# A change to a kernel

A Trainium2 kernel in Tile. Each change is traced through the code before it is run; then its result is given, and at the end why.

## The inputs

From the reference program:

~~~python
D_MODEL = 1024
BATCH = 1
SEQ = 256
DEPTH = 1
GLA_HEADS = 4
GLA_DK = D_MODEL // 2 // GLA_HEADS
GLA_DV = D_MODEL // GLA_HEADS
GLA_LOWRANK = 16
GLA_TAU = 16.0
GLA_CHUNK = 64
FNET_GROUPS = 4
FNET_GW = D_MODEL // 8
MEM_LEN = 256
MEM_HEADS = 4
MEM_HD = D_MODEL // 8
N_BRANCH = 3
N_EXPERTS = 32
TOP_K = 4
D_FF = D_MODEL
SWIGLU_LIMIT = 7.0
SWIGLU_ALPHA = 1.702
MOE_BLOCK = 256
LN_EPS = 1e-5
RMS_EPS = 1e-6
DN_ALPHA = (2.0 * DEPTH) ** 0.25
DN_BETA = (8.0 * DEPTH) ** -0.25
QK_W = GLA_HEADS * GLA_DK
V_W = GLA_HEADS * GLA_DV
R_W = V_W
FN_W = FNET_GROUPS * FNET_GW
MQ_W = MEM_HEADS * MEM_HD
GATE_W = N_BRANCH * D_MODEL
IN_SIZES = (QK_W, QK_W, V_W, R_W, GLA_LOWRANK, GLA_LOWRANK, FN_W, MQ_W, GATE_W)
IN_WIDTH = sum(IN_SIZES)
kernel_name = "hybrid_gla_fnet_memxattn_moe_encoder"
~~~

The reference program's inputs, by name, type and shape:

~~~text
x: float32 [1, 256, 1024]
mem: float32 [1, 256, 1024]
ln_in_g: float32 [1024]
ln_in_b: float32 [1024]
ln_mem_g: float32 [1024]
ln_mem_b: float32 [1024]
w_in: float32 [1, 1024, 7200]
b_in: float32 [1, 7200]
w_decay_f: float32 [1, 16, 512]
b_decay_f: float32 [1, 512]
w_decay_b: float32 [1, 16, 512]
b_decay_b: float32 [1, 512]
gla_norm_g: float32 [1, 256]
w_br_gla: float32 [1, 1024, 1024]
w_br_fnet: float32 [1, 512, 1024]
w_br_mem: float32 [1, 512, 1024]
w_mem_kv: float32 [1, 1024, 1024]
w_out: float32 [1, 1024, 1024]
b_out: float32 [1, 1024]
ln1_g: float32 [1, 1024]
ln1_b: float32 [1, 1024]
w_router: float32 [1, 1024, 32]
b_router: float32 [1, 32]
w_gu: float32 [1, 32, 1024, 2048]
b_gu: float32 [1, 32, 2048]
w_down: float32 [1, 32, 1024, 1024]
b_down: float32 [1, 32, 1024]
ln2_g: float32 [1, 1024]
ln2_b: float32 [1, 1024]
~~~

## The kernel

This version passes the check below. Parts that the changes do not touch are left out, as marked.

~~~python
import math
from contextlib import ExitStack
import numpy as np
import concourse.bass as bass
import concourse.tile as tile
from concourse import mybir
from concourse._compat import with_exitstack
F32 = mybir.dt.float32
F32R = mybir.dt.float32r
U32 = mybir.dt.uint32
AF = mybir.ActivationFunctionType
ALU = mybir.AluOpType
AX = mybir.AxisListType
PSUM = bass.MemoryType.PSUM
D = 1024
S = 256
H = 4
NE = 32
ALPHA = 2.0 ** 0.25
LN_EPS = 1e-5
RMS_EPS = 1e-6
QSCALE = 128.0 ** -0.5
def shape_constants():
# ... lines 24 to 27 left out
    before = (i[:, None] < i[None, :]) * 1.0
    ones = np.ones((128, 128))
    rows = np.tile(np.eye(NE), (4, 1))
# ... lines 31 to 39 left out
    pos = np.concatenate([cpos[0], cpos[1], spos[0], spos[1]], 1)
    return {"c_keep": keep.astype(np.float32), "c_mix": mix.astype(np.float32), "c_pos": pos.astype(np.float32)}
class Ctx:
    pass
class Rstd:
    def __init__(self, K, v, eps, n):
        sm = K.small
        self.K, self.n = K, n
        self.ve = sm.tile([128, 8], F32, name="ve", tag="sm")[:, :n]
        self.y = sm.tile([128, 8], F32, name="rsy", tag="sm")[:, :n]
        K.nc.vector.tensor_scalar(self.ve, v, eps, None, ALU.add)
        K.nc.gpsimd.tensor_tensor(self.y, self.ve, K.mhalf[:, :n], ALU.pow)
    def end(self):
        nc, ve, y = self.K.nc, self.ve, self.y
        t = self.K.small.tile([128, 8], F32, name="rst", tag="sm")[:, :self.n]
        if self.n == 1:
            nc.vector.scalar_tensor_tensor(t, y, ve, y, ALU.mult, ALU.mult)
        else:
            nc.vector.tensor_tensor(t, y, y, ALU.mult)
            nc.vector.tensor_tensor(t, t, ve, ALU.mult)
        nc.vector.tensor_scalar(t, t, -0.5, 1.5, ALU.mult, ALU.add)
        nc.vector.tensor_tensor(y, y, t, ALU.mult)
        return y
def rstd(K, v, eps, n):
    return Rstd(K, v, eps, n).end()
def ln_stats(K, x):
    nc, sm = K.nc, K.small
    st = sm.tile([128, 2, 6], F32, name="bst", tag="st")
    for j in range(2):
        nc.vector.bn_stats(st[:, j], x[:, j * 512:(j + 1) * 512])
    mv = sm.tile([128, 2], F32, name="bmv", tag="mv")
    nc.vector.bn_aggr(mv, st)
    return mv
def ln_apply(K, x, mv, r, g, b, out, cut=D):
    nc = K.nc
    if cut < D:
        c = slice(cut, D)
        t = K.small.tile([128, 8], F32, name="nmr", tag="sm")[:, 0:1]
        nc.vector.scalar_tensor_tensor(t, mv[:, 0:1], -1.0, r, ALU.mult, ALU.mult)
# ... lines 79 to 81 left out
    if cut:
        c = slice(0, cut)
        nc.vector.scalar_tensor_tensor(out[:, c], x[:, c], mv[:, 0:1], g[:, c], ALU.subtract, ALU.mult)
        nc.vector.scalar_tensor_tensor(out[:, c], out[:, c], r, b[:, c], ALU.mult, ALU.add)
def layer_norm(K, x, g, b, out):
    mv = ln_stats(K, x)
    ln_apply(K, x, mv, rstd(K, mv[:, 1:2], LN_EPS, 1), g, b, out, 768)
def split(K, src, hi, lo):
    K.nc.scalar.activation(hi, src, AF.Copy)
    K.nc.vector.tensor_tensor(lo, src, hi.bitcast(F32), ALU.subtract)
class Split:
    def __init__(self, hi, lo):
        self.hi, self.lo = hi, lo
    def at(self, k, sl=slice(0, S)):
        return self.hi[k // 4][:, k % 4, sl], self.lo[k // 4][:, k % 4, sl]
def transpose_split(K, x, tau, T, j):
    nc = K.nc
    ps = K.ps.tile([128, 4, 128], F32, name="tps", tag="ms")
    for c in range(4):
        nc.tensor.transpose(ps[:, c], x[:, (j * 4 + c) * 128:(j * 4 + c + 1) * 128], K.ident)
    sl = slice(tau * 128, tau * 128 + 128)
    split(K, ps, T.hi[j][:, :, sl], T.lo[j][:, :, sl])
def mm3(K, out, w, x, first, last):
    nc = K.nc
    (wh, wl), (xh, xl) = w, x
    nc.tensor.matmul(out, wh, xh, start=first, stop=False)
    nc.tensor.matmul(out, wh, xl, start=False, stop=False)
    nc.tensor.matmul(out, wl, xh, start=False, stop=last)
def load_w(K, W, c0, n, kn, eng=None):
    w = K.wraw.tile([128, 2048], F32, name="wraw", tag="wraw")[:, :kn * n].rearrange("p (k n) -> p k n", k=kn)
    (eng or K.nc.sync).dma_start(w, W[:, c0:c0 + n].rearrange("(k p) n -> p k n", p=128))
    return w
def split_w(K, w):
    m, n = w.shape[1:]
    parts = []
    for name in ("whi", "wlo"):
        t = K.wspl.tile([128, 1024], F32R, name=name, tag=name)[:, :m * n]
        parts.append(t.rearrange("p (m n) -> p m n", m=m))
    split(K, w, *parts)
    return parts
class Background:
    def __init__(self, wait):
        self.todo, self.debt = [], -wait
    def add(self, gen):
        self.todo.append(gen)
    def step(self):
        while self.todo:
            try:
                return next(self.todo[0])
            except StopIteration:
                self.todo.pop(0)
        return None
    def tick(self, us):
        self.debt = min(self.debt + us, 4.0)
        while self.debt > 0:
            c = self.step()
            if c is None:
                return
            self.debt -= c
    def finish(self, gen):
        while gen in self.todo:
            self.step()
@with_exitstack
def mixer(ctx: ExitStack, K, A):
    tc, nc = K.tc, K.nc
    pool = lambda name, bufs: ctx.enter_context(tc.tile_pool(name=name, bufs=bufs))
    P = {n: pool(n, bufs) for n, bufs in (("o", 4), ("wraw", 3), ("n", 2), ("m", 4), ("mone", 1), ("wspl", 4), ("g", 2))}
    K.pool, K.wraw, K.wspl, one = P, P["wraw"], P["wspl"], P["mone"]
    K.ps = ctx.enter_context(tc.tile_pool(name="mps", bufs=4, space=PSUM))
    bg = Background(K.WAIT)
    TICK = K.TICK
    def at(name, shape=(4, S), dt=F32, tag="m"):
        return K.pool[tag].tile([128, *shape], dt, name=name, tag="a")
    def split_tiles(name, n, tag):
        return Split(*[[at(f"{name}{part}{j}", dt=F32R, tag=tag) for j in range(n)] for part in "hl"])
    def late(ap, src):
        nc.sync.dma_start(ap, src)
    def load_bc(name, ap, tag):
        t = at(name, (D,), tag=tag)
        late(t, ap[None, :].broadcast_to([128, D]))
        return t
    w_in, b_in = A["w_in"][0], A["b_in"][0]
    hs = K.h1
    nc.scalar.preload_act_table_set("natural_log_exp_and_others")
    first = K.early.tile([128, 4, D], F32, name="first", tag="ring0")
# ... lines 167 to 174 left out
    cm = one.tile([128, 384], F32, name="cm")
    chan, amask = cm[:, 0:128], [cm[:, 128:256], cm[:, 256:384]]
    brow = one.tile([64, 128], F32, name="brow")
    bT = one.tile([128, 64], F32, name="bT")
    blr = one.tile([32, 1], F32, name="blr")
    lrT = one.tile([33, S], F32, name="lrT")
    nc.gpsimd.memset(brow, 0.0)
    nc.gpsimd.memset(lrT[32:33], 1.0)
    hTt = K.early.tile([128, 4, 4, S], F32R, name="hT", tag="ring3")
    hT = Split([hTt[:, 0], hTt[:, 1]], [hTt[:, 2], hTt[:, 3]])
    part = K.early.tile([128, 4, D], F32, name="parts", tag="ring2")
    part2 = K.early.tile([128, 4, D], F32, name="parts2", tag="ring4")
    part3 = K.early.tile([128, 4, D], F32, name="parts3", tag="ring5")
    def at_part(i, shape=(4, S), part=part):
        names = "abc"[:len(shape)]
        return part[:, i].rearrange(f"p ({' '.join(names)}) -> p {' '.join(names)}", **dict(zip(names[1:], shape[1:])))
    for ap, src in ((blr, b_in[3072:3104].rearrange("(p c) -> p c", c=1)),
                    (brow[0:24], b_in[0:3072].rearrange("(c p) -> c p", p=128)),
# ... lines 193 to 195 left out
        nc.scalar.dma_start(ap, src)
    half = [slice(0, 512), slice(512, 768), slice(768, D)]
    V, act, gp = nc.vector, nc.scalar, nc.gpsimd
    with tc.manual_schedule(engines={mybir.EngineType.DVE, mybir.EngineType.PE, mybir.EngineType.Activation}):
        idle = K.ps.tile([128, 128], F32, name="idle", tag="ms")
# ... lines 201 to 207 left out
        for tau, r in enumerate((r0, r1)):
            rs_[tau] = r.end()
            c = half[2]
            t = K.small.tile([128, 8], F32, name="nmr", tag="sm")[:, 0:1]
# ... lines 212 to 217 left out
        for tau in range(2):
            c = half[0]
            V.scalar_tensor_tensor(hs[tau][:, c], hs[tau][:, c], rs_[tau], b[:, c], ALU.mult, ALU.add)
        for tau in range(2):
# ... lines 222 to 231 left out
    gla = K.early.tile([128, 4, D], F32, name="gla", tag="ring0")
# ... lines 233 to 237 left out
    def project_T(W, c0, nch, X, kn, evac, first=None):
        m = 16 // kn
        for u in range(0, nch, m):
            wu = first[u // m] if first else load_w(K, W, c0 + u * 128, m * 128, kn)
            for pr in range(0, m, 2):
                w = wu[:, :, pr * 128:pr * 128 + 256]
                ps = K.ps.tile([128, 2, S], F32, name="pj", tag="pj")
# ... lines 245 to 251 left out
    def project_tok(W, c0, X, evac, last=False, eng=None):
        ws = [load_w(K, W, c0 + half * 256, 256, 8) for half in range(2)]
        ps = [K.ps.tile([128, 2, 256], F32, name="pj", tag="pj") for _ in range(2)]
        def run(tau, half, parts):
            sl = slice(tau * 128, tau * 128 + 128)
            for k in range(8):
                hi, lo = parts[k // 4]
                mm3(K, ps[tau][:, half], X.at(k, sl), (hi[:, k % 4], lo[:, k % 4]), k == 0, k == 7)
        allp = []
        for half in range(2):
            parts = [split_w(K, ws[half][:, i * 4:i * 4 + 4]) for i in range(2)]
            allp.append(parts)
            run(0, half, parts)
            bg.tick(TICK)
            if not last:
                run(1, half, parts)
                bg.tick(TICK)
        if last:
            K.order = tc.manual_schedule(engines={mybir.EngineType.DVE, mybir.EngineType.PE})
            K.order.__enter__()
        evac(0, ps[0].rearrange("p c n -> p (c n)"))
# ... lines 273 to 276 left out
    ps = K.ps.tile([128, 2, S], F32, name="pj", tag="pj")
# ... lines 278 to 281 left out
    psb = K.ps.tile([128, 64], F32, name="psb", tag="ms")
# ... lines 283 to 286 left out
    for tau in range(2):
# ... lines 288 to 291 left out
    def mem_norm_gen():
        ms = []
        for x in xm:
            ms.append(ln_stats(K, x))
            yield 1.4
        rs = [rstd(K, m[:, 1:2], LN_EPS, 1) for m in ms]
        yield 0.8
        for tau in range(2):
            ln_apply(K, xm[tau], ms[tau], rs[tau], gm, bm, xm[tau], 0)
            yield 0.1
    def mem_turn_gen():
        for tau in range(2):
            for j in range(2):
                transpose_split(K, xm[tau], tau, mT, j)
                yield 0.7
# ... lines 307 to 311 left out
    def decay_gen():
        for d in range(2):
            la = at_part(d, part=part3)
            for hp in range(2):
                ps = K.ps.tile([128, 2, S], F32, name="lps", tag="ms")
# ... lines 317 to 327 left out
                yield 0.7
            r = slice(None) if d == 0 else slice(None, None, -1)
            flat = la.rearrange("p h s -> p (h s)")
            cum[d] = at_part(d, (D,))
# ... lines 332 to 336 left out
    def ev_qk(c, ps):
        for j in range(2):
            cc = c + j
            if cc < 4:
                nc.vector.tensor_scalar(qT[:, cc], ps[:, j], bT[:, cc:cc + 1], QSCALE, ALU.add, ALU.mult)
            else:
                nc.scalar.activation(kT[:, cc - 4], ps[:, j], AF.Identity, bias=bT[:, cc:cc + 1])
    project_T(w_in, 0, 8, hT, 8, ev_qk, wq)
    qin, kin, cross = [None] * 2, [None] * 2, [None] * 2
    shift = None
    def gla_gen():
        for d in range(2):
            c3 = cum[d].rearrange("p (n c) -> p n c", c=128)
            c4 = cum[d].rearrange("p (h t c) -> p h t c", t=2, c=128)
            src, dst = (0, 1) if d == 0 else (1, 0)
            mid, end = (63, 127) if d == 0 else (64, 0)
            x = cross[d] = at(f"x{d}", (2, H, 128), tag="o")
            q4 = qT.rearrange("p h (t c) -> p h t c", t=2)
# ... lines 355 to 378 left out
    for u in range(2):
        sl = slice(u * 512, (u + 1) * 512)
        project_tok(w_in, 1024 + u * 512, hT,
                    lambda tau, ps: nc.vector.tensor_tensor(v[tau][:, sl], ps, bv[:, sl], ALU.add))
# ... lines 383 to 394 left out
    def ev_mk(c, ps):
        nc.vector.tensor_copy(mkT[:, c:c + 2], ps)
    def ev_id(dst, bcol):
        def ev(c, ps):
            for j in range(2):
                nc.scalar.activation(dst[:, c + j], ps[:, j], AF.Identity, bias=bT[:, bcol + c + j:bcol + c + j + 1])
        return ev
    project_T(w_in, 3616, 4, hT, 8, ev_id(mqT, 28))
    bg.finish(memg)
    project_T(A["w_mem_kv"][0], 0, 4, mT, 8, ev_mk)
    pT = [None, None]
    def attn_gen():
        for m in range(2):
            pT[m] = at(f"pT{m}", (H, S), tag="m")
        for tau in range(2):
            p = at_part(2 + tau, (H, 256))
            nm = K.small.tile([128, 8], F32, name="nm", tag="sm")
            sm = K.small.tile([128, 8], F32, name="smx", tag="sm")
            for hp in range(2):
                ps = K.ps.tile([128, 2, 256], F32, name="scps", tag="ms")
# ... lines 415 to 428 left out
            for m in range(2):
                ps = K.ps.tile([128, H, 128], F32, name="ptps", tag="ms")
# ... lines 431 to 439 left out
    project_T(w_in, 3104, 4, hT, 8, ev_id(fnT, 24))
    bg.finish(attng)
    os_ = [None, None]
    small = K.early.tile([128, 4, 4, S], F32R, name="small", tag="ring4")
    omT, yfT = [Split([small[:, i]], [small[:, i + 1]]) for i in (0, 2)]
    def inner_gen():
        att, attx = [], []
        for tau in range(2):
            sl = slice(tau * 128, tau * 128 + 128)
            both = at_part(tau, (2, H, 128))
            for d in range(2):
                ps = K.ps.tile([128, H, 128], F32, name="aps", tag="ms")
# ... lines 452 to 461 left out
        for d in range(2):
            ps = K.ps.tile([128, H, 128], F32, name="xps", tag="ms")
# ... lines 464 to 468 left out
        for tau in range(2):
            o = os_[tau] = at_part(tau, (H, 256))
            ss = K.small.tile([128, 8], F32, name="oss", tag="sm")[:, :H]
            for hp in range(2):
                ps = K.ps.tile([128, 2, 256], F32, name="ops", tag="ms")
                for j in range(2):
                    hh = hp * 2 + j
                    vs = slice(hh * 256, (hh + 1) * 256)
                    nc.tensor.matmul(ps[:, j], att[tau][:, hh], v[tau][:, vs], start=True, stop=False)
                    nc.tensor.matmul(ps[:, j], attx[1 - tau][:, hh], v[1 - tau][:, vs], start=False, stop=True)
                nc.scalar.activation(o[:, hp * 2:hp * 2 + 2], ps, AF.Copy)
                for j in range(2):
                    hh = hp * 2 + j
                    junk = one.tile([128, 256], F32, name="junk", tag="junk", bufs=1)
# ... lines 483 to 487 left out
    def om_gen():
        for hp in range(2):
            ps = K.ps.tile([128, 2, S], F32, name="omps", tag="ms")
            for j in range(2):
                hh = hp * 2 + j
                for m in range(2):
                    nc.tensor.matmul(ps[:, j], mv[:, m, hh * 128:hh * 128 + 128], pT[m][:, hh],
                                     start=m == 0, stop=m == 1)
            split(K, ps, omT.hi[0][:, hp * 2:hp * 2 + 2], omT.lo[0][:, hp * 2:hp * 2 + 2])
            yield 0.7
    def fnet_gen():
# ... lines 499 to 503 left out
        for tau in range(2):
            ps = K.ps.tile([128, 4, 128], F32, name="cdps", tag="ms")
# ... lines 506 to 515 left out
        for gp in range(2):
            ps = K.ps.tile([128, 2, S], F32, name="pdps", tag="ms")
            for j in range(2):
                for half, table, sl, to in ((0, cpos, slice(0, 129), slice(0, 129)), (1, spos, slice(1, 128), slice(129, S))):
                    for tau in range(2):
                        nc.tensor.matmul(ps[:, j, to], ab[tau][:, gp * 2 + j, half * 128:half * 128 + 128],
# ... lines 522 to 530 left out
    def residual_gen():
        bo = at_part(1, (D,), part3)
        late(bo, A["b_out"].broadcast_to([128, D]))
        for tau in range(2):
            nc.scalar.activation(hs[tau], hs[tau], AF.Copy, scale=ALPHA)
            nc.gpsimd.tensor_tensor(hs[tau], hs[tau], bo, ALU.add)
            yield 0
# ... lines 538 to 541 left out
    def ev_r(c, ps):
        dst = rs[c // 4]
        for j in range(2):
            cc = 16 + c + j
            nc.scalar.activation(dst[:, (c + j) % 4], ps[:, j], AF.Sigmoid, bias=bT[:, cc:cc + 1])
        for j in range(2):
            cc = 16 + c + j
            s = dst[:, (c + j) % 4]
            nc.vector.scalar_tensor_tensor(s, ps[:, j], bT[:, cc:cc + 1], s, ALU.add, ALU.mult)
    bg.finish(glag)
    project_T(w_in, 2048, 8, hT, 8, ev_r)
    oT = split_tiles("oT", 2, "o")
    def ot_gen():
        for tau in range(2):
            for j in range(2):
                ps = K.ps.tile([128, 4, 128], F32, name="otps", tag="ms")
                of = os_[tau].rearrange("p h v -> p (h v)")
                for c in range(4):
                    cc = j * 4 + c
                    nc.tensor.transpose(ps[:, c], of[:, cc * 128:cc * 128 + 128], K.ident)
                sl = slice(tau * 128, tau * 128 + 128)
                t = at("ot", (4, 128), tag="m")
                for c in range(2):
# ... lines 565 to 571 left out
    for bi in (1, 2, 0):
        if bi == 1:
            K.early_load(1)
        if bi == 2:
            bg.finish(resg)
            K.early_load(0)
        if bi == 0:
            K.early_load(5)
        gt = gates[bi] = []
        tiles = [at(f"gt{bi}{j}", tag="mn"[bi]) for j in range(2)] if bi != 2 else None
        def ev_g(c, ps):
            gt.append(tiles[c // 4][:, c % 4:c % 4 + 2] if tiles else K.ps.tile([128, 2, S], F32, name="gt2", tag="ms"))
            for j in range(2):
                cc = 32 + bi * 8 + c + j
                nc.scalar.activation(gt[c // 2][:, j], ps[:, j], AF.Sigmoid, bias=bT[:, cc:cc + 1])
        project_T(w_in, 4128 + bi * 1024, 8, hT, 8, ev_g)
    bg.finish(otg)
    K.early_load(2)
    mgT = [None, None]
    merged = gates[1]
    for bi, name, X, kn, gen in ((1, "w_br_fnet", yfT, 4, fnetg), (2, "w_br_mem", omT, 4, omg),
                                 (0, "w_br_gla", oT, 8, otg)):
        bg.finish(gen)
        def ev_y(c, ps):
            j = c // 4
# ... lines 597 to 611 left out
    st = [K.small.tile([128, 2, 6], F32, name=f"st{t}", tag="st") for t in range(2)]
    class Merged:
        @staticmethod
        def at(k, sl):
            return mgT[k // 4].at(k % 4, sl)
    for u in range(2):
        sl = slice(u * 512, (u + 1) * 512)
        if u == 0:
            K.early_load(4)
        def ev_o(tau, ps):
            nc.vector.tensor_tensor(hs[tau][:, sl], hs[tau][:, sl], ps, ALU.add)
            nc.vector.bn_stats(st[tau][:, u], hs[tau][:, sl])
            if u == 1:
                mv_ = K.small.tile([128, 2], F32, name="bmv", tag="mv")
                nc.vector.bn_aggr(mv_, st[tau])
                r = Rstd(K, mv_[:, 1:2], LN_EPS, 1)
                nc.vector.scalar_tensor_tensor(hs[tau], hs[tau], mv_[:, 0:1], g1, ALU.subtract, ALU.mult)
                nc.vector.scalar_tensor_tensor(hs[tau], hs[tau], r.end(), b1, ALU.mult, ALU.add)
        project_tok(A["w_out"][0], u * 512, Merged, ev_o, last=u == 1)
def new_unit(K, shape):
    i = K.slot_no % K.NRING
    K.slot_no += 1
    return (K.early if i in K.EARLY else K.ring[i]).tile([128, *shape], F32, name="wexp", tag=f"ring{i}")
def load_gu(K, A, p, i, w=None):
    if (p, i) in K.loaded:
        return K.loaded[p, i]
    w = K.loaded[p, i] = w or new_unit(K, (2, 2 * D))
    src = A["w_gu"][0, 2 * p + i % 2, i // 2 * 256:i // 2 * 256 + 256].rearrange("(p k) n -> p k n", p=128)
    K.tc.keep_in_program_order(K.nc.sync.dma_start(w, src))
    return w
def load_down(K, A, p, i):
    w = new_unit(K, (4, D))
    K.nc.sync.dma_start(w, A["w_down"][0, 2 * p + i % 2, i // 2 * 512:i // 2 * 512 + 512].rearrange(
        "(p k) n -> p k n", p=128))
    return w
def swiglu(nc, g, s, out, gate, up):
    nc.vector.tensor_scalar(g, gate, 7.0, None, ALU.min)
    nc.scalar.activation(s, g, AF.Sigmoid, scale=1.702)
    nc.vector.tensor_scalar(out, up, 7.0, -7.0, ALU.min, ALU.max)
    nc.vector.tensor_tensor(g, g, s, ALU.mult)
    nc.vector.scalar_tensor_tensor(out, out, 1.0, g, ALU.add, ALU.mult)
@with_exitstack
def moe(ctx, K, A):
    tc, nc = K.tc, K.nc
    h1 = K.h1
    K.ring = {i: ctx.enter_context(tc.tile_pool(name=f"ring{i}", bufs=1, reuse_waits="tile")) for i in (6, 8, 7, 9)}
    big = ctx.enter_context(tc.tile_pool(name="mbig", bufs=2, reuse_waits="tile"))
    one = ctx.enter_context(tc.tile_pool(name="mone", bufs=1, reuse_waits="tile"))
    ps = ctx.enter_context(tc.tile_pool(name="eps", bufs=2, space=PSUM, reuse_waits="tile"))
    gps = lambda: ps.tile([128, 512], F32, name="gps", tag="g", bufs=4)
    yps = lambda: ps.tile([128, 512], F32, name="yps", tag="y", bufs=2)
    mps = lambda: ps.tile([128, 512], F32, name="mps", tag="m", bufs=2)
    bias, wr, br = K.bias, K.wr, K.br
    mask = one.tile([128, 2, NE], F32, name="mask")
    wts, slot, sm = K.wts, K.slot, K.small
    iota = K.iota[:, :NE]
    top = []
    shp = [128, 2, 2, 64]
    def onehot(p, tau, P):
        sh = [128, 2, 64]
        nc.vector.tensor_tensor(P[:, tau], K.iota1[:, None, :].broadcast_to(sh),
                                slot[:, tau, 2 * p:2 * p + 2, None].broadcast_to(sh), ALU.is_equal)
    def pick(p, tau, P, t, j, last, first):
        for c in range(4):
            f0 = j * 512 + c // 2 * 256
            nc.tensor.matmul(t[:, c], h1[tau][:, f0 + c % 2:f0 + 256:2],
                             P[:, tau].rearrange("p e s -> p (e s)"), start=first and c == 0, stop=last,
                             skip_group_check=True)
    def new_P():
        return big.tile([128, 2, 2, 64], F32, name="P", tag="P", bufs=2)
    P0 = new_P()
    t0 = [mps().rearrange("p (c n) -> p c n", c=4) for _ in range(2)]
    hrT, lgs = [None, None], [None, None]
    def turn(tau):
        hrT[tau] = big.tile([128, 8, 128], F32, name="hrT", tag="xT")
        for j in range(2):
            t = yps().rearrange("p (c n) -> p c n", c=4)
            for c in range(4):
                nc.tensor.transpose(t[:, c], h1[tau][:, j * 4 + c::8], K.ident)
            nc.scalar.activation(hrT[tau][:, j * 4:j * 4 + 4], t, AF.Copy)
    def score(tau, ks):
        if not ks.start:
            lgs[tau] = gps()[:, :NE]
        for k in range(ks.start, ks.stop):
            nc.tensor.matmul(lgs[tau], hrT[tau][:, k], wr[:, k], start=k == 0, stop=k == 7)
    def choose(tau):
        lg = one.tile([128, NE], F32, name=f"lg{tau}")
        nc.vector.tensor_tensor(lg, lgs[tau], br, ALU.add)
        mx = one.tile([128, 8], F32, name=f"mx{tau}")
        ix = sm.tile([128, 8], U32, name="ix", tag="sm")
        xf = sm.tile([128, 8], F32, name="xf", tag="sm")
        nc.vector.max(mx, lg)
        nc.vector.max_index(ix, mx, lg)
        nc.vector.tensor_copy(xf, ix)
        eq = big.tile([128, NE, 4], F32, name="eq", tag="sel", bufs=2)
        nc.vector.tensor_tensor(eq, iota[:, :, None].broadcast_to([128, NE, 4]),
                                xf[:, None, :4].broadcast_to([128, NE, 4]), ALU.is_equal)
        nc.vector.reduce_sum(mask[:, tau], eq, AX.X)
        top.append((mx, eq))
    def place(tau):
        pp = gps()[:, :NE]
        if tau:
            nc.tensor.matmul(pp, K.ones, mask[:, 0], start=True, stop=False)
        nc.tensor.matmul(pp, K.before, mask[:, tau], start=tau == 0, stop=True)
        nc.vector.scalar_tensor_tensor(slot[:, tau], pp, 1.0, mask[:, tau], ALU.add, ALU.mult)
        onehot(0, tau, P0)
    idle = gps()[:, :128]
    def spin(n, out=None):
        for _ in range(n):
            ins = nc.tensor.matmul(idle if out is None else out, K.ident, K.ident, start=True, stop=True)
            if out is not None:
                tc.keep_in_program_order(ins)
    spin(2)
    turn(0)
    spin(2)
    score(0, slice(0, 8))
    spin(6)
    turn(1)
    spin(2)
    choose(0)
    score(1, slice(0, 4))
    place(0)
    score(1, slice(4, 8))
    choose(1)
    for j in range(2):
        pick(0, 0, P0, t0[j], j, False, True)
    place(1)
    for j in range(2):
        pick(0, 1, P0, t0[j], j, True, False)
    K.order.__exit__(None, None, None)
    def gather(p):
        if p:
            P = new_P()
            for tau in range(2):
                onehot(p, tau, P)
        else:
            P = P0
        xT = big.tile([128, 8, 128], F32, name="xT", tag="xT")
        for j in range(2):
            t = mps().rearrange("p (c n) -> p c n", c=4) if p else t0[j]
            for tau in range(2):
                if p:
                    pick(p, tau, P, t, j, tau == 1, tau == 0)
            nc.scalar.activation(xT[:, j * 4:j * 4 + 4], t, AF.Copy)
        return xT, P
    def weigh(p, P):
        t = gps()
        for tau in range(2):
            nc.tensor.transpose(t[:, tau * 128:tau * 128 + 128], P[:, tau].rearrange("p e s -> p (e s)"), K.ident)
        G = big.tile([128, S], F32R, name="G", tag="G", bufs=2)
        nc.scalar.activation(G, t[:, :S], AF.Copy)
        t = gps()
        for tau in range(2):
            nc.tensor.matmul(t[:, 0:2], P[:, tau].rearrange("p e s -> p (e s)"), wts[:, tau, 2 * p:2 * p + 2],
                             start=tau == 0, stop=tau == 1)
        w = big.tile([128, 1], F32, name="sw", tag="sw", bufs=2)
        for e in range(2):
            nc.scalar.activation(w[e * 64:e * 64 + 64], t[e * 64:e * 64 + 64, e:e + 1], AF.Copy)
        return G, w
    for p, k in [(p, k) for p in range(2) for k in range(8)][:K.NRING + 2]:
        if (p, k) not in ((0, 7), (1, 2)):
            load_gu(K, A, p, k)
    K.loaded[0, 7] = [big.tile([128, 2 * D], F32, name="wexp", tag=tag, bufs=1) for tag in ("work", "y")]
    for k, w in enumerate(K.loaded[0, 7]):
        nc.sync.dma_start(w, A["w_gu"][0, 1, 768:1024].rearrange("(p k) n -> p k n", p=128)[:, k])
    load_gu(K, A, 1, 2, K.res.tile([128, 2, 2 * D], F32, name="wexp", tag="sum", bufs=1))
    xT, P = gather(0)
    z = K.z = [None, None]
    for tau, (mx, eq) in enumerate(top):
        nm = sm.tile([128, 8], F32, name="nmx", tag="sm")
        nc.vector.tensor_scalar(nm[:, 0:1], mx[:, 0:1], -1.0, None, ALU.mult)
        ex = sm.tile([128, 8], F32, name="ex", tag="sm")
        su = sm.tile([128, 8], F32, name="su", tag="sm")
        nc.scalar.activation(ex[:, :4], mx[:, :4], AF.Exp, bias=nm[:, 0:1], accum_out=su[:, 0:1])
        nc.vector.reciprocal(su[:, 0:1], su[:, 0:1])
        nc.vector.tensor_scalar(ex[:, :4], ex[:, :4], su[:, 0:1], None, ALU.mult)
        nc.vector.tensor_tensor(eq, eq, ex[:, None, :4].broadcast_to([128, NE, 4]), ALU.mult)
        nc.vector.reduce_sum(wts[:, tau], eq, AX.X)
    cp = gps()[:1, :NE]
    for tau in range(2):
        nc.tensor.matmul(cp, K.ones[:, 0:1], mask[:, tau], start=tau == 0, stop=tau == 1)
    cm = sm.tile([128, 8], F32, name="cm", tag="sm")
    ci = one.tile([1, 1], mybir.dt.int32, name="ci")
    nc.vector.reduce_max(cm[:1, 0:1], cp, AX.X)
    nc.vector.tensor_copy(ci, cm[:1, 0:1])
    GU_ROWS = [(n * 32, 0) for n in range(4)]
    DN_ROWS = [(n * 32, 512) for n in range(2)]
    def add_bias(acc, p, at, first):
        t = big.tile([128, 2, 64], F32, name="sel", tag="sel", bufs=2)
        nc.gpsimd.tensor_copy(t, K.rows[:, 2 * p:2 * p + 2, None].broadcast_to([128, 2, 64]))
        for ac, (r0, c0) in zip(acc, at):
            r = slice(r0, r0 + 32)
            nc.tensor.matmul(ac, t[r].rearrange("k e s -> k (e s)"), bias[r, c0:c0 + ac.shape[-1]], start=first,
                             stop=not first, skip_group_check=True)
    def pair_mm(acc, xT, k, w, first, last):
        for e in range(2):
            nc.tensor.matmul(acc[e * 64:e * 64 + 64], xT[:, k, e * 64:e * 64 + 64], w[e], start=first, stop=last,
                             skip_group_check=True)
    def up(p, xT):
        g = [gps() for _ in range(4)]
        early = p > 0
        if early:
            add_bias(g, p, GU_ROWS, True)
        for k in range(8):
            if k % 2 == 0:
                ws = [load_gu(K, A, p, k + e) for e in range(2)]
            for n in range(4):
                cols = slice(n * 512, n * 512 + 512)
                pair_mm(g[n], xT, k, [w[k % 2][:, cols] if isinstance(w, list) else w[:, k % 2, cols] for w in ws],
                        not early and k == 0, early and k == 7)
        if not early:
            add_bias(g, p, GU_ROWS, False)
        if p == 0:
            K.work = big.tile([128, 2, D], F32, name="work", tag="work", bufs=1)
        a = K.work[:, 0]
        t = big.tile([128, 4, 512], F32, name="sg", tag="y", bufs=1)
        for i in range(2):
            swiglu(nc, t[:, i], t[:, 2 + i], a[:, i * 512:i * 512 + 512], g[i], g[2 + i])
        return a
    def transpose_act(p, a, last):
        aT = K.work[:, 1].rearrange("p (k n) -> p k n", k=8)
        for j in range(2):
            t = gps().rearrange("p (c n) -> p c n", c=4)
            for c in range(4):
                nc.tensor.transpose(t[:, c], a[:, j * 4 + c::8] if last else a[:, j * 512 + c:j * 512 + 512:4], K.ident)
            nc.scalar.activation(aT[:, j * 4:j * 4 + 4], t, AF.Copy)
        return aT
    def leave(y, acc, w, sl):
        nc.scalar.activation(y[:, 0, sl], acc, AF.Copy, scale=w)
        nc.vector.scalar_tensor_tensor(y[:, 1, sl], acc, w, y[:, 0, sl].bitcast(F32), ALU.mult, ALU.subtract)
    def new_y():
        return big.tile([128, 2, D], F32R, name="y", tag="y", bufs=1)
    def down(p, aT, w):
        yy = [yps() for _ in range(2)]
        add_bias(yy, p, DN_ROWS, True)
        for i in range(2):
            ws = [load_down(K, A, p, i * 2 + e) for e in range(2)]
            for k in range(4):
                for n in range(2):
                    pair_mm(yy[n], aT, i * 4 + k, [x[:, k, n * 512:n * 512 + 512] for x in ws], False, i * 4 + k == 7)
                if p == NE // 2 - 2 and i * 4 + k in (1, 3, 5):
                    spin(2, mps()[:, :128])
        y = new_y()
        for n in range(2):
            leave(y, yy[n], w, slice(n * 512, n * 512 + 512))
        return y
    def combine(y, G, sl, first=False, psum=None):
        for tau in range(2):
            c = (psum or mps)()[:, :sl.stop - sl.start]
            for i in range(2):
                nc.tensor.matmul(c, G[:, tau * 128:tau * 128 + 128], y[:, i, sl], start=i == 0, stop=i == 1)
            if first:
                nc.vector.scalar_tensor_tensor(z[tau][:, sl], h1[tau][:, sl], ALPHA, c, ALU.mult, ALU.add)
            else:
                nc.vector.tensor_tensor(z[tau][:, sl], z[tau][:, sl], c, ALU.add)
    def last_parts(p):
        parts = ((slice(0, 512), gps(), (0, 4, 8)), (slice(512, 768), gps()[:, :256], (0, 8)),
                 (slice(768, 1024), gps()[:, :256], (0, 4, 8)))
        add_bias([ps for _, ps, _ in parts], p, [(0, 512), (32, 512), (32, 768)], True)
        return parts
    def last_down(p, aT, G, sw, parts):
        src = [A["w_down"][0, 2 * p + e].rearrange("(p k) n -> p k n", p=128) for e in range(2)]
        y = new_y()
        st = one.tile([128, 2, 4, 6], F32, name="st2")
        for sl, ps, ks in parts:
            for k0, k1 in zip(ks, ks[1:]):
                w = new_unit(K, (2, k1 - k0, sl.stop - sl.start))
                for e in range(2):
                    nc.sync.dma_start(w[:, e], src[e][:, k0:k1, sl])
                for k in range(k0, k1):
                    pair_mm(ps, aT, k, [w[:, e, k - k0] for e in range(2)], False, k == 7)
            leave(y, ps, sw, sl)
            combine(y, G, sl)
            for c in range(sl.start // 256, sl.stop // 256):
                for tau in range(2):
                    nc.vector.bn_stats(st[:, tau, c], z[tau][:, c * 256:c * 256 + 256])
        return st
    def norm_rows(gb):
        t = big.tile([128, 2, 128], F32, name="nsel", tag="P", bufs=2)
        nc.gpsimd.tensor_copy(t, K.rows[:, 0:2, None].broadcast_to([128, 2, 128]))
        for r0, o in zip((64, 96), gb):
            for n in range(2):
                ps = mps()
                nc.tensor.matmul(ps, t[r0:r0 + 2, n], bias[r0:r0 + 2, 512:1024], start=True, stop=True)
                nc.scalar.activation(o[:, n * 512:n * 512 + 512], ps, AF.Copy)
    held = None
    for p in range(NE // 2):
        a = up(p, xT)
        if p == 1:
            t = K.res.tile([128, 4, D], F32, name="sum", tag="sum", bufs=1)
            z[:], gb = (t[:, 0], t[:, 1]), (t[:, 2], t[:, 3])
        if held:
            y = down(p - 1, held[0], held[2])
        nxt = gather(p + 1) if p + 1 < NE // 2 else (None, None)
        aT = transpose_act(p, a, p == NE // 2 - 1)
        if p == NE // 4:
            norm_rows(gb)
        G, w = weigh(p, P)
        if p == NE // 2 - 1:
            parts = last_parts(p)
        if held:
            for n in range(2):
                combine(y, held[1], slice(n * 512, n * 512 + 512), p == 1, (yps, mps)[n])
        held = (aT, G, w)
        xT, P = nxt
    finish(K, A, [K.work[:, 0], K.work[:, 1]], last_down(p, *held, parts), *gb)
    K.many = nc.values_load(ci, min_val=0, max_val=256)
@with_exitstack
def overflow(ctx, K, A):
    tc, nc, h1, z, slot, wts = K.tc, K.nc, K.h1, K.z, K.slot, K.wts
    one = ctx.enter_context(tc.tile_pool(name="oone", bufs=1))
    sb = ctx.enter_context(tc.tile_pool(name="osb", bufs=2))
    ps = ctx.enter_context(tc.tile_pool(name="ops", bufs=2, space=PSUM))
    NS = 192
    parts = ((0, 128), (128, 64))
    bias = one.tile([NE, 3 * D], F32, name="obias")
    nc.sync.dma_start(bias[:, 0:2 * D], A["b_gu"][0])
    nc.sync.dma_start(bias[:, 2 * D:], A["b_down"][0])
    ctr = one.tile([128, 1], F32, name="ctr")
    nc.vector.memset(ctr, 0.0)
    with tc.For_i(0, NE, 1) as e:
        oh = sb.tile([128, NE], F32, name="oh")
        nc.vector.tensor_scalar(oh, K.iota[:, :NE], ctr, None, ALU.is_equal)
        col = sb.tile([128, 2, 2], F32, name="col")
        for i, t in enumerate((slot, wts)):
            tmp = sb.tile([128, 2, NE], F32, name="tmp")
            nc.vector.tensor_tensor(tmp, t, oh[:, None, :].broadcast_to([128, 2, NE]), ALU.mult)
            nc.vector.reduce_sum(col[:, i], tmp, AX.X)
        eq = sb.tile([NE, 1], F32, name="eq")
        er = sb.tile([NE, 128], F32, name="er")
        nc.vector.tensor_scalar(eq, K.pidx[:NE], ctr[:NE], None, ALU.is_equal)
        nc.vector.tensor_scalar(er, K.ones[:NE], eq, None, ALU.mult)
        nc.vector.tensor_scalar(ctr, ctr, 1.0, None, ALU.add)
        P = sb.tile([128, 2, NS], F32, name="oP")
        W = sb.tile([128, 2, NS], F32, name="oW")
        cs = sb.tile([128, 3, 2], F32, name="cs")
        for g in range(3):
            nc.vector.tensor_scalar(cs[:, g], col[:, 0], -64.0 * (g + 1), None, ALU.add)
        for tau in range(2):
            for g in range(3):
                nc.vector.tensor_scalar(P[:, tau, g * 64:g * 64 + 64], K.iota1, cs[:, g, tau:tau + 1], None,
                                        ALU.is_equal)
            nc.vector.tensor_scalar(W[:, tau], P[:, tau], col[:, 1, tau:tau + 1], None, ALU.mult)
        xT = sb.tile([128, 8, NS], F32, name="oxT")
        for c in range(8):
            t = ps.tile([128, 512], F32, name="ot", tag="t")
            for tau in range(2):
                nc.tensor.matmul(t[:, :NS], h1[tau][:, c::8], P[:, tau], start=tau == 0, stop=tau == 1)
            nc.scalar.activation(xT[:, c], t[:, :NS], AF.Copy)
        G = sb.tile([128, 2, S], F32, name="oG")
        for i, (s0, n) in enumerate(parts):
            t = ps.tile([128, 512], F32, name="ot", tag="t")
            for tau in range(2):
                nc.tensor.transpose(t[:n, tau * 128:tau * 128 + 128], W[:, tau, s0:s0 + n], K.ident)
            nc.scalar.activation(G[:n, i], t[:n, :S], AF.Copy)
        act = sb.tile([128, 2, D], F32, name="oact", bufs=1)
        wg = A["w_gu"][0, e].rearrange("(p k) (j n) -> p k j n", p=128, j=2)
        wd = A["w_down"][0, e].rearrange("(p k) n -> p k n", p=128)
        for hf in range(2):
            cols = slice(hf * 512, hf * 512 + 512)
            acc = [[ps.tile([128, 512], F32, name="oacc", tag="acc", bufs=4) for j in range(2)] for _ in parts]
            for i, (s0, n) in enumerate(parts):
                for j in range(2):
                    nc.tensor.matmul(acc[i][j][:n], er[:, :n], bias[:, j * D + hf * 512:j * D + hf * 512 + 512],
                                     start=True, stop=False)
            for k in range(8):
                w = sb.tile([128, 2, 512], F32, name="ow", tag="ow", bufs=4)
                nc.sync.dma_start(w, wg[:, k, :, cols])
                for i, (s0, n) in enumerate(parts):
                    for j in range(2):
                        nc.tensor.matmul(acc[i][j][:n], xT[:, k, s0:s0 + n], w[:, j], start=False, stop=k == 7)
            for i, (s0, n) in enumerate(parts):
                g = sb.tile([128, 512], F32, name="og")
                s = sb.tile([128, 512], F32, name="os")
                swiglu(nc, g[:n], s[:n], act[:n, i, cols], acc[i][0][:n], acc[i][1][:n])
        aT = sb.tile([128, 8, NS], F32, name="oaT", bufs=1)
        for c in range(8):
            t = ps.tile([128, 512], F32, name="ot", tag="t")
            for i, (s0, n) in enumerate(parts):
                nc.tensor.transpose(t[:, s0:s0 + n], act[:n, i, c::8], K.ident[:n, :n])
            nc.scalar.activation(aT[:, c], t[:, :NS], AF.Copy)
        for hf in range(2):
            cols = slice(hf * 512, hf * 512 + 512)
            acc = [ps.tile([128, 512], F32, name="oacc", tag="acc", bufs=4) for _ in parts]
            for i, (s0, n) in enumerate(parts):
                nc.tensor.matmul(acc[i][:n], er[:, :n], bias[:, 2 * D + hf * 512:2 * D + hf * 512 + 512],
                                 start=True, stop=False)
            for k in range(8):
                w = sb.tile([128, 2, 512], F32, name="ow", tag="ow", bufs=4)
                nc.sync.dma_start(w[:, 0], wd[:, k, cols])
                for i, (s0, n) in enumerate(parts):
                    nc.tensor.matmul(acc[i][:n], aT[:, k, s0:s0 + n], w[:, 0], start=False, stop=k == 7)
            y = sb.tile([128, 2, 512], F32, name="oy")
            for i, (s0, n) in enumerate(parts):
                nc.scalar.activation(y[:n, i], acc[i][:n], AF.Copy)
            for tau in range(2):
                t = ps.tile([128, 512], F32, name="ot", tag="t")
                for i, (s0, n) in enumerate(parts):
                    nc.tensor.matmul(t, G[:n, i, tau * 128:tau * 128 + 128], y[:n, i], start=i == 0, stop=i == 1)
                nc.vector.tensor_tensor(z[tau][:, cols], z[tau][:, cols], t, ALU.add)
def finish(K, A, o, st, g, b):
    nc, z, sm = K.nc, K.z, K.small
    with K.tc.manual_schedule(engines={mybir.EngineType.DVE}):
        mv = sm.tile([128, 2, 2], F32, name="mv2", tag="sm4", bufs=2)
        for tau in range(2):
            nc.vector.bn_aggr(mv[:, tau], st[:, tau])
        m = mv[:, :, 0]
        r = Rstd(K, mv[:, :, 1], LN_EPS, 2)
        for tau in range(2):
            nc.vector.scalar_tensor_tensor(o[tau], z[tau], m[:, tau:tau + 1], g, ALU.subtract, ALU.mult)
        r = r.end()
        for tau in range(2):
            nc.vector.scalar_tensor_tensor(o[tau], o[tau], r[:, tau:tau + 1], b, ALU.mult, ALU.add)
            nc.sync.dma_start(A["out"][0, tau * 128:tau * 128 + 128], o[tau])
def block(tc, A):
    nc = tc.nc
    K = Ctx()
    K.tc, K.nc = tc, nc
    K.TICK, K.WAIT = 1.05, 0.0
    with tc.tile_pool(name="cst", bufs=1) as c, tc.tile_pool(name="small", bufs=8) as sm, \
            tc.tile_pool(name="early", bufs=1, reuse_waits="tile") as early:
        K.small = sm
        kp = c.tile([128, A["c_keep"].shape[1]], F32, name="kp")
        K.kp = kp
        K.ident, K.before, K.ones, K.iota = kp[:, :128], kp[:, 128:256], kp[:, 256:384], kp[:, 384:449]
        K.pidx, K.CAP = kp[:, 449:450], 64
        K.iota1 = K.iota[:, 1:65]
        K.rows = kp[:, 450:482]
        K.bias = c.tile([128, D], F32, name="ebias")
        K.mhalf = c.tile([128, 8], F32, name='mh')
        nc.gpsimd.memset(K.mhalf, -0.5)
        K.h1 = [c.tile([128, D], F32, name=f'h1{t}') for t in range(2)]
        K.wr = c.tile([128, 8, NE], F32, name="wr")
        K.br = c.tile([128, NE], F32, name="br")
        K.early = early
        K.EARLY, K.NRING, K.slot_no, K.loaded = (0, 1, 2, 3, 4, 5), 10, 0, {}
        def early_load(e):
            w = early.tile([128, 2, 2 * D], F32, name="wexp", tag=f"ring{e}")
            load_gu(K, A, 0, e, w)
            K.slot_no += 1
        K.early_load = early_load
        mixer(K, A)
        with tc.tile_pool(name="res", bufs=1, side="right", reuse_waits="tile") as c:
            K.wts = c.tile([128, 2, NE], F32, name="wts")
            K.slot = c.tile([128, 2, NE], F32, name="slot")
            K.res = c
            moe(K, A)
            with tc.If(K.many > K.CAP):
                overflow(K, A)
                with tc.tile_pool(name="fin", bufs=1) as pool:
                    st = pool.tile([128, 2, 4, 6], F32, name="st3")
                    gb = []
                    for name in ("ln2_g", "ln2_b"):
                        gb.append(pool.tile([128, D], F32, name=name))
                        nc.sync.dma_start(gb[-1], A[name].broadcast_to([128, D]))
                    for tau in range(2):
                        for q in range(4):
                            nc.vector.bn_stats(st[:, tau, q], K.z[tau][:, q * 256:q * 256 + 256])
                    finish(K, A, [pool.tile([128, D], F32, name=f"o2{t}") for t in range(2)], st, *gb)
_INS = ["x", "mem", "ln_in_g", "ln_in_b", "ln_mem_g", "ln_mem_b", "w_in", "b_in", "w_decay_f", "b_decay_f",
        "w_decay_b", "b_decay_b", "gla_norm_g", "w_br_gla", "w_br_fnet", "w_br_mem", "w_mem_kv", "w_out", "b_out",
        "ln1_g", "ln1_b", "w_router", "b_router", "w_gu", "b_gu", "w_down", "b_down", "ln2_g", "ln2_b"]
def kernel(**inputs):
# ... lines 1075 to 1079 left out
    arrays, A = {}, {}
    for name, a in data.items():
        arrays[f"in_{name}_dram"] = a
        A[name] = nc.dram_tensor(f"in_{name}_dram", a.shape, mybir.dt.from_np(a.dtype), kind="ExternalInput").ap()
    A["out"] = nc.dram_tensor("out_0_dram", (1, S, D), F32, kind="ExternalOutput").ap()
    with tile.TileContext(nc) as tc:
        block(tc, A)
    r = run_bass_kernel_spmd(nc, [arrays], core_ids=[0])
    return r.results[0]["out_0_dram"]
~~~

## The check

Each version is built for the chip and then run in the instruction-level simulator with its race detector on. The run must end, and the outputs must be finite and agree with the reference within bounds. A version can fail by a data race, a semaphore race, a deadlock, NaN or inf, wrong values, a read of memory that it has not written, or a refusal by the build. The simulator fills memory that was never written with NaN and refuses most reads of bytes that still belong to an earlier tile. Tile gives a tile its slot at its first write; tiles of one tag take their slots in the order in which the code first writes them, while other ready work may be reordered; a deadlock over slots is found when the kernel is built.

## Change 1, to the kernel above

~~~diff
--- before.py
+++ after.py
@@ -739,13 +739,12 @@
     for j in range(2):
         pick(0, 1, P0, t0[j], j, True, False)
     K.order.__exit__(None, None, None)
-    def gather(p):
-        if p:
-            P = new_P()
-            for tau in range(2):
-                onehot(p, tau, P)
-        else:
-            P = P0
+    def choice(p):
+        P = new_P()
+        for tau in range(2):
+            onehot(p, tau, P)
+        return P
+    def gather(p, P):
         xT = big.tile([128, 8, 128], F32, name="xT", tag="xT")
         for j in range(2):
             t = mps().rearrange("p (c n) -> p c n", c=4) if p else t0[j]
@@ -753,7 +752,7 @@
                 if p:
                     pick(p, tau, P, t, j, tau == 1, tau == 0)
             nc.scalar.activation(xT[:, j * 4:j * 4 + 4], t, AF.Copy)
-        return xT, P
+        return xT
     def weigh(p, P):
         t = gps()
         for tau in range(2):
@@ -775,7 +774,7 @@
     for k, w in enumerate(K.loaded[0, 7]):
         nc.sync.dma_start(w, A["w_gu"][0, 1, 768:1024].rearrange("(p k) n -> p k n", p=128)[:, k])
     load_gu(K, A, 1, 2, K.res.tile([128, 2, 2 * D], F32, name="wexp", tag="sum", bufs=1))
-    xT, P = gather(0)
+    xT, P = gather(0, P0), P0
     z = K.z = [None, None]
     for tau, (mx, eq) in enumerate(top):
         nm = sm.tile([128, 8], F32, name="nmx", tag="sm")
@@ -895,26 +894,31 @@
                 nc.tensor.matmul(ps, t[r0:r0 + 2, n], bias[r0:r0 + 2, 512:1024], start=True, stop=True)
                 nc.scalar.activation(o[:, n * 512:n * 512 + 512], ps, AF.Copy)
     held = None
-    for p in range(NE // 2):
-        a = up(p, xT)
-        if p == 1:
-            t = K.res.tile([128, 4, D], F32, name="sum", tag="sum", bufs=1)
-            z[:], gb = (t[:, 0], t[:, 1]), (t[:, 2], t[:, 3])
-        if held:
-            y = down(p - 1, held[0], held[2])
-        nxt = gather(p + 1) if p + 1 < NE // 2 else (None, None)
-        aT = transpose_act(p, a, p == NE // 2 - 1)
-        if p == NE // 4:
-            norm_rows(gb)
-        G, w = weigh(p, P)
-        if p == NE // 2 - 1:
-            parts = last_parts(p)
-        if held:
-            for n in range(2):
-                combine(y, held[1], slice(n * 512, n * 512 + 512), p == 1, (yps, mps)[n])
-        held = (aT, G, w)
-        xT, P = nxt
-    finish(K, A, [K.work[:, 0], K.work[:, 1]], last_down(p, *held, parts), *gb)
+    with tc.manual_schedule(engines={mybir.EngineType.DVE, mybir.EngineType.PE, mybir.EngineType.Activation}):
+        for p in range(NE // 2):
+            a = up(p, xT)
+            if p == 1:
+                t = K.res.tile([128, 4, D], F32, name="sum", tag="sum", bufs=1)
+                z[:], gb = (t[:, 0], t[:, 1]), (t[:, 2], t[:, 3])
+            more = p + 1 < NE // 2
+            if more:
+                P1 = choice(p + 1)
+            if held:
+                y = down(p - 1, held[0], held[2])
+            if more:
+                xT = gather(p + 1, P1)
+            aT = transpose_act(p, a, p == NE // 2 - 1)
+            G, w = weigh(p, P)
+            if p == NE // 4:
+                norm_rows(gb)
+            if p == NE // 2 - 1:
+                parts = last_parts(p)
+            if held:
+                for n in range(2):
+                    combine(y, held[1], slice(n * 512, n * 512 + 512), p == 1, (yps, mps)[n])
+            held = (aT, G, w)
+            P = P1
+        finish(K, A, [K.work[:, 0], K.work[:, 1]], last_down(p, *held, parts), *gb)
     K.many = nc.values_load(ci, min_val=0, max_val=256)
 @with_exitstack
 def overflow(ctx, K, A):
~~~

### Trace

1. The diff, hunk by hunk.
 - `gather(p)` is split. `choice(p)` draws a tile of tag `"P"` (`bufs=2`) and writes it by `onehot` on VectorE. `gather(p, P)` draws `xT` (tag `"xT"`, two slots by the pool) and two `mps` banks.
 - `gather` now returns only `xT`.
 - The first call becomes `xT, P = gather(0, P0), P0`.
 - The loop and `finish` go under `tc.manual_schedule` for DVE, PE and Activation. `choice(p + 1)` sits before `down`, `gather(p + 1, P1)` after it. `weigh` moves ahead of `norm_rows`, and `P = P1` ends the trip.

2. Names. At p=0, `xT` and `P` come from the tuple, whose right side has two members, matching the single return value. `P1` is set when `more` holds, that is p=0..14. At p=15, `P1` is still the tile of choice(15), so `P = P1` is defined, and nothing reads it afterwards. At p=7, `P` is the tile of choice(7), set at p=6, and `weigh(7, P)` gets its own pair. In trip p, `up(p, xT)` runs before `xT` is rebound by `gather(p + 1, P1)`, so `up` sees its own `xT`. At p=15 there is no rebinding. `held` carries `aT, G, w` as before.

3. With three engines fixed to code order, which slot waits can point forward? A wait is harmless if every access of the tile it waits for stands earlier in code. Each tag needs that test.

4. Tag `"P"`, two slots A and B. P0 holds A. At p=0 choice(1) takes B; gather(1) and `weigh(0, P0)` follow. At p=1 choice(2) needs A, whose last reader is weigh(0), one trip earlier. In general choice(p+1) waits for weigh(p-1). The early placement of `choice` before `down` does not change this, because weigh(p-1) belongs to the preceding trip.

5. The middle trip p=8 adds a third tile, `nsel` in `norm_rows`, also tag `"P"`. Say P8 is in A and P9 in B. Is there a cycle? `nsel` is written by `nc.gpsimd.tensor_copy` and needs a free slot. P9 is held until weigh(9), so A must come free. The readers of P8 are gather(8) at p=7 and `weigh(8, P)`, which now stands before `norm_rows(gb)`. In the old order, weigh(8) stood after it; under fixed PE order the `norm_rows` matmul would then have waited for a matmul behind it. The moved line removes that.
 At p=9, choice(10) draws again: P9 in B is live until weigh(9), later in the trip. `nsel` in A has its last reader in the four matmuls of p=8. The slots come from a free pool, so choice(10) takes A. At p=10, choice(11) takes B after weigh(9). No forward wait remains. First writes in code order are P9, nsel, P10, as the tag rule wants.

6. Tag `"g"`, four banks. `up(p)` takes four, and both `swiglu` calls read all four inside `up`. `transpose_act` takes two, each read by an ACT copy; `weigh` takes two, each read by ACT copies. All readers precede up(p+1). At p=15, `last_parts` takes three after weigh(15), and they live into `last_down`. Nothing after it draws a fourth beyond capacity: `combine` uses `yps` or `mps`. Closed by counts of 4, 2, 2, 3.

7. Tags `"m"` and `"y"` of PSUM, two banks each. In a trip, `down` takes two `yps`, read by `leave` at its end. `gather` takes two `mps`, each followed by an ACT copy. `norm_rows` takes four `mps` one by one, each with a copy. `combine` takes two `yps` for n=0 and two `mps` for n=1, each followed by its VectorE read. At p=15, `spin(2, mps()[:, :128])` draws three `mps`, written by PE and read by nobody, so each frees after its writes. `t0` is read by `gather(0, P0)` ahead of the block. Every release is upstream in code. Could a TensorE write and an ACT read meet in one bank? The Trainium skill's PSUM page says two engines on one bank and quadrant at once raise an error; here each read of a bank depends on its matmuls, and redraws wait on the release, both ordered by Tile's semaphores.

8. SBUF tag `"y"`, one slot. At p=0 the slot holds half of unit (0,7), read by up(0) at k=7; then `sg` is written at the end of up(0). At p=1: `sg(1)`, then y(0) by `leave` in down(0), then `combine(y...)`. At p=2 `sg(2)` waits for combine of y(0), at p=1. At p=15: sg(15), y(14), combine, then the `new_y()` of `last_down`. Serial throughout, and sg's readers are the `swiglu` instructions, ahead of `down`. Tag `"work"` is likewise: its unit half is read in up(0) before `K.work` is drawn, so no forward wait exists.

9. `K.work` overwrite: `aT` is `K.work[:, 1]`. down(p-1) reads aT(p-1), then `transpose_act(p)` overwrites it; fixed PE order keeps that direction. `a` in half 0 is read by transpose_act(p) before up(p+1) rewrites it. In `finish`, `o` uses both halves after `last_down`'s matmuls, ordered by tracked dependencies.

10. Other tags. `xT`: gather(p+1) needs the slot of xT(p-1), read by up(p-1). `G`, two slots: G(p) is drawn while G(p-1) is read by `combine` of the trip; G(p-2) ended a trip earlier. `sw`: w(p-1) is read in down(p-1), ahead of weigh(p). `sel`: each GpSimd copy waits on matmuls two draws back; the `eq` tiles finish in the top loop, before the block. `sm`: `finish` draws three of eight.

11. Weights and z. The order of `new_unit` calls is unchanged, since `choice` draws no ring slot. Trip 1 draws ring0 to ring3 for (1,4) to (1,7), whose former readers are matmuls of up(0). Unit (1,2) in tag `"sum"` is read by up(1) before z's first write in `combine` with `first` at p=1. `gb` is written by `norm_rows` at p=8 and read first in `finish`.

12. Data. `onehot(p+1)` reads `slot`, written by `place` before the block, and no loop line rewrites it. `wts` is written in the top loop before weigh(0). Values are those of the old code; only positions moved. `finish` opens a second `manual_schedule` for DVE inside the first, and `spin` calls `keep_in_program_order` within it; the Trainium skill does not say how these nest, and the printed lines show no conflict in order. The left-out mixer parts are untouched.

13. Weighing. No forward slot wait, stale read or undefined name was found. The riskiest new access is the `nsel` write at p=8, taking P8's slot under fixed PE order; it is closed by `G, w = weigh(p, P)` now standing before `norm_rows(gb)`. A residual doubt is the nested schedule block. The forecast is a pass.

Verdict before the run: it passes the check (chance of passing: 86 in 100).

### Result

The version passed the check. It also gave the right result on a Trainium2 chip.

## Why change 1 passed

A near version deadlocked:

~~~text
DeadlockException: Deadlock detected!
Tile sel_5742 (needed by I-5743, InstTensorCopy from kernel.py::800) is waiting for a slot of tag 'sel' (without tag= or offset=, a tile's tag is its name) of pool 'mbig' (bufs=2); all of that tag's slots are held by sel_5527, sel_5629.
Tile nsel_5482 (needed by I-5483, InstTensorCopy from kernel.py::890) is waiting for a slot of tag 'P' of pool 'mbig' (bufs=2); all of that tag's slots are held by P_5180, P_5395.
Tile wexp_5653 (needed by I-5654, InstDMACopy from kernel.py::644) is waiting for a slot of tag 'ring2' of pool 'early' (bufs=1); all of that tag's slots are held by wexp_5533.
[cut]
~~~

From that version to this one:

~~~diff
--- before.py
+++ after.py
@@ -909,7 +909,7 @@
                 xT = gather(p + 1, P1)
             aT = transpose_act(p, a, p == NE // 2 - 1)
+            G, w = weigh(p, P)
             if p == NE // 4:
                 norm_rows(gb)
-            G, w = weigh(p, P)
             if p == NE // 2 - 1:
                 parts = last_parts(p)
~~~

The tightest place is trip p=8. Tag `"P"` has two slots. When `norm_rows(gb)` draws `nsel`, the tiles of choice(8) and choice(9) hold both. The second is needed until weigh(9), a trip later, so only the first can free, and its last reader is the `weigh(8, P)` call. Under `tc.manual_schedule` TensorE follows code order, so that call must precede `norm_rows`, whose matmul reads `nsel`. The line `G, w = weigh(p, P)` stands there.

The near version differs only in having that line after `norm_rows(gb)`. Its message says `nsel_5482`, needed by I-5483 (`InstTensorCopy`), waits for tag `'P'`, held by `P_5180` and `P_5395`; these are likely the tiles of choice(8) and choice(9). The matmul on `nsel` then stands in front of the transposes and matmuls of `weigh(8, P)`, whose end would free the slot. The waits on `sel_5742` and `wexp_5653` are likely consequences; the message is cut.

In the kernel before the change the same order was safe because the loop had no fixed schedule: weigh(8) could run ahead of `norm_rows`.

The deciding rule, a slot freed only after its last access while an engine keeps code order, comes from the code and the message. The near version yields no program; this one also gave the right result on the chip.

The trace in hindsight. The forecast was right. Step 5 decided it: it found the two held slots, named `weigh(8, P)` as the last reader, and predicted that the old order would have made the `norm_rows` matmul wait on work behind it, which the near version's message confirms. Recounted: four `norm_rows` matmuls, three `mps` draws by `spin`, three `sm` draws in `finish`, choice calls for p=0 to 14. Step 11's "ring0 to ring3" needs `K.slot_no` to be 10 at trip 1, and the ten units that count there before the loop give that however many of them are early loads. That ring3 held a unit read by up(0) rests on a left-out line, because the five printed `early_load` calls do not include 3. Step 12's doubt over the nested `manual_schedule` is settled for this version by the pass.

To carry over. When a loop that shares a slot tag between a per-trip tile and an occasional extra tile is put under a fixed engine order, find the trip with the extra tile and check that the last reader of the tile it displaces comes earlier in code than the extra tile's users on that engine.
